# A change to a kernel

A Trainium2 kernel in raw Bass. Each change is traced through the code before it is run; then its result is given, and at the end why.

## The inputs

From the reference program:

~~~python
D_MODEL = 2048
BATCH = 1
SEQ = 256
DEPTH = 1
GRID_W = 64
CTX_LEN = 256
NA_HEADS = 8
NA_HEAD_DIM = 128
NA_WIDTH = NA_HEADS * NA_HEAD_DIM
NA_WIN_ROWS = 8
NA_WIN_COLS = 16
DIFF_HEADS = 8
DIFF_HEAD_DIM = 64
DIFF_V_DIM = 2 * DIFF_HEAD_DIM
DIFF_QK_WIDTH = DIFF_HEADS * 2 * DIFF_HEAD_DIM
DIFF_V_WIDTH = DIFF_HEADS * DIFF_V_DIM
N_QKV = 3 * NA_WIDTH + 2 * DIFF_QK_WIDTH + DIFF_V_WIDTH
N_GATE = 2 * D_MODEL
D_FF = 5632
CONV_WIDTH = 3
Q_BLOCK = 128
ROPE_BASE = 10000.0
EPS = 1e-6
kernel_name = "hybrid_natten_diffattn_convffn_dit_block"
_drawn_inputs = setup_inputs
def setup_inputs(seed: int = 0) -> dict:
    key = jax.random.key(seed)
    ks = jax.random.split(key, 24)
    f = jnp.float32
    nrm = lambda k, shp, s: jax.random.normal(k, shp, f) * s
    return {
        "x": nrm(ks[0], (BATCH, SEQ, D_MODEL), 1.0),
        "c": nrm(ks[1], (BATCH, D_MODEL), 1.0),
        "ctx": nrm(ks[2], (BATCH, CTX_LEN, D_MODEL), 1.0),
        "c_ctx": nrm(ks[3], (D_MODEL,), 1.0),
        "ada_w": nrm(ks[4], (DEPTH, D_MODEL, 6 * D_MODEL), 0.5 * D_MODEL ** -0.5),
        "ada_b": nrm(ks[5], (DEPTH, 6 * D_MODEL), 0.02),
        "norm1_g": 1.0 + nrm(ks[6], (DEPTH, D_MODEL), 0.05),
        "w_in": nrm(ks[7], (DEPTH, D_MODEL, N_QKV + N_GATE), D_MODEL ** -0.5),
        "na_rpb": nrm(ks[8], (DEPTH, NA_HEADS, 2 * NA_WIN_ROWS - 1, 2 * NA_WIN_COLS - 1), 0.1),
        "diff_lambda": nrm(ks[9], (DEPTH, 4, DIFF_HEAD_DIM), 0.1),
        "diff_norm_g": 1.0 + nrm(ks[10], (DEPTH, DIFF_V_DIM), 0.05),
        "w_branch_a": nrm(ks[11], (DEPTH, NA_WIDTH, D_MODEL), NA_WIDTH ** -0.5),
        "w_branch_b": nrm(ks[12], (DEPTH, DIFF_V_WIDTH, D_MODEL), DIFF_V_WIDTH ** -0.5),
        "w_out": nrm(ks[13], (DEPTH, D_MODEL, D_MODEL), D_MODEL ** -0.5),
        "norm2_g": 1.0 + nrm(ks[14], (DEPTH, D_MODEL), 0.05),
        "ffn_w_up": nrm(ks[15], (DEPTH, D_MODEL, 2 * D_FF), D_MODEL ** -0.5),
        "ffn_conv_w": nrm(ks[16], (DEPTH, CONV_WIDTH, 2 * D_FF), CONV_WIDTH ** -0.5),
        "ffn_conv_b": nrm(ks[17], (DEPTH, 2 * D_FF), 0.02),
        "ffn_w_down": nrm(ks[18], (DEPTH, D_FF, D_MODEL), D_FF ** -0.5),
        "final_norm_g": 1.0 + nrm(ks[19], (D_MODEL,), 0.05),
    }
def setup_inputs(seed=0):
    import zlib
    import numpy as np
    out = dict(_drawn_inputs(seed))
    spreads = {}
    factors = {'norm1_g': 8.0,
     'na_rpb': 8.0,
     'diff_lambda': 8.0,
     'diff_norm_g': 7.314,
     'norm2_g': 3.541,
     'ffn_conv_b': 8.0}
    for name, (base, spread) in spreads.items():
        noise = np.random.default_rng([zlib.crc32(name.encode()), seed]).standard_normal(out[name].shape)
        drawn = base * np.exp(spread * noise) if base else spread * noise
        out[name] = __import__('jax').numpy.asarray(drawn.astype(out[name].dtype))
    for name, factor in factors.items():
        out[name] = (out[name] * factor).astype(out[name].dtype)
    return out
~~~

## The kernel

This version passes the check below. Parts that the changes do not touch are left out, as marked.

~~~python
import math
from contextlib import ExitStack
import numpy as np
import concourse.bass as bass
from concourse import mybir
F32 = mybir.dt.float32
F32R = mybir.dt.float32r
ACT = mybir.ActivationFunctionType
ALU = mybir.AluOpType
AX = mybir.AxisListType
P = 128
D = 2048
SEQ = 256
GRID_W = 64
ROWS = SEQ // GRID_W
HEADS = 8
HD = 128
WIDTH = HEADS * HD
WIN_ROWS = 8
# ... lines 20 to 28 stand in the diff
EPS = 1e-6
LAMBDA_INIT = 0.8 - 0.6 * math.exp(0.0)
NA_SCALE = HD ** -0.5
DIFF_SCALE = MAP_DIM ** -0.5
MASKED = -1e30
KC = D // P
TOK = SEQ // P
UNIT = 1024
GROUP = 512
TILES = GROUP // P
SLOTS = 8
SPLIT_SLOTS = 4
ADA_SLOTS = 4
FF_TILES = D_FF // P
FF_GROUPS = D_FF // GROUP
QA, KA, VA, QB, KB, VB = (n * WIDTH for n in range(6))
GATE_A = 6 * WIDTH
GATE_B = GATE_A + D
JOB_NA = 8
JOB_DIFF = 14
JOB_MERGE = 20
JOB_OUT = 32
JOB_UP = 36
JOB_DOWN = JOB_UP + 2 * FF_GROUPS
PROJECTIONS = [("k", KA), ("k", KA + GROUP), ("v", VA), ("v", VA + GROUP), ("q", QA), ("q", QA + GROUP),
               ("k", KB), ("k", KB + GROUP), ("v", VB), ("v", VB + GROUP), ("q", QB), ("q", QB + GROUP)]
FIRST_HALF = [("ada", block, kc) for block in (0, 2) for kc in range(KC)]
SECOND_HALF = [("ada", block, kc) for block in (1, 3) for kc in range(KC)]
HEAD = (FIRST_HALF + SECOND_HALF[0:10] + [("k", 0)] + SECOND_HALF[10:17] + [("k", 1)] + SECOND_HALF[17:24]
        + [("k", 2)] + SECOND_HALF[24:32] + [("k", s) for s in range(3, SLOTS)])
K_UNITS = [HEAD.index(("k", s)) for s in range(SLOTS)]
ADA_BLOCKS = (0, 2, 1, 3)
BLOCK_ENDS = [HEAD.index(("ada", block, KC - 1)) for block in ADA_BLOCKS]
MID = len(FIRST_HALF) - 1
TURN_AFTER = {-1: (0,), 0: (1,), 1: (2,), 4: (3,), 5: (4,), 12: (5, 6), 21: (7,)}
MODULATE_AFTER = {8: (0, 1), 9: (2,), 10: (3, 4), 16: (5, 6), 25: (7,)}
SPLIT_AFTER = {8: (0,), 9: (1,), 10: (2,), 11: (3,), 12: (4,), 16: (5,), 17: (6,), 25: (7,)}
TURN_BANKS = [0, 1, 2, 6, 7, 6, 7, 4, 4, 6, 7, 5, 4, 6, 7, 5]
ADA_JOBS = [9, 9, 10, 10, 11, 11, 12, 13, 14, 14, 15, 15, 16, 16, 17, 17]
ADA_GROUPS = len(ADA_JOBS)
ADA_BEFORE_NA = sum(j < JOB_DIFF for j in ADA_JOBS)
ADA_FIRST_COL = 2 * D
C_IDENT, C_ROT, C_COS, C_SIN, C_MASK, C_SEL = 0, 128, 256, 512, 768, 832
C_ALL = 834
V_C, V_CC, V_ADAB, V_N1, V_N2, V_CONV, V_CONVB, V_DNG = 0, 16, 32, 128, 144, 160, 424, 512
V_ALL = 513
def shape_constants():
    k = np.zeros((P, C_ALL), np.float32)
    k[:, C_IDENT:C_IDENT + P] = np.eye(P)
    quarter = MAP_DIM // 4
    for m in range(P // MAP_DIM):
        for pair in range(2):
            a = m * MAP_DIM + 2 * pair * quarter
# ... lines 82 to 84 left out
    t = np.arange(SEQ)
    inv = (np.float32(10000.0) ** (-np.arange(quarter, dtype=np.float32) / np.float32(quarter))).astype(np.float32)
    ang_r = (t // GRID_W).astype(np.float32)[:, None] * inv[None]
    ang_c = (t % GRID_W).astype(np.float32)[:, None] * inv[None]
    ang = np.concatenate([ang_r, ang_r, ang_c, ang_c], axis=1).T
    k[:, C_COS:C_COS + SEQ] = np.tile(np.cos(ang), (2, 1))
    k[:, C_SIN:C_SIN + SEQ] = np.tile(np.sin(ang), (2, 1))
    col = np.arange(P) % GRID_W
    start = np.clip(col - WIN_COLS // 2, 0, GRID_W - WIN_COLS)[:, None]
    key = np.arange(GRID_W)[None]
    k[:, C_MASK:C_MASK + GRID_W] = np.where((key >= start) & (key < start + WIN_COLS), 0.0, MASKED)
    k[0:2, C_SEL] = 1.0
    k[2:4, C_SEL + 1] = 1.0
    return k
def block_program(nc, x, c, ctx, c_ctx, ada_w, ada_b, norm1_g, w_in, na_rpb, diff_lambda, diff_norm_g,
                  w_branch_a, w_branch_b, w_out, norm2_g, ffn_w_up, ffn_conv_w, ffn_conv_b, ffn_w_down,
                  final_norm_g, constants, out):
    base = nc.sbuf_base + (-nc.sbuf_base) % 64
    kb = 1024
    def place(name, at, shape, dtype=F32):
        return nc.alloc_sbuf_tensor_at(name, shape, dtype, offset=base + at)
    raw = place("raw", 0, [P, SLOTS, UNIT])
    w_hi = place("w_hi", 32 * kb, [P, SPLIT_SLOTS, UNIT], F32R)
    w_lo = place("w_lo", 48 * kb, [P, SPLIT_SLOTS, UNIT], F32R)
    lat, con = 64 * kb, 96 * kb
    hT = place("hT", lat, [P, 2, 2, KC, SEQ], F32R)
    junk = place("junk", lat, [P, D])
    h2T = place("h2T", lat, [P, KC, 2, SEQ], F32R)
    aT_hi = place("aT_hi", con, [P, HEADS, SEQ], F32R)
    aT_lo = place("aT_lo", con + 8 * kb, [P, HEADS, SEQ], F32R)
    bT_hi = place("bT_hi", con + 16 * kb, [P, HEADS, SEQ], F32R)
    bT_lo = place("bT_lo", con + 24 * kb, [P, HEADS, SEQ], F32R)
    rope_tmp = place("rope_tmp", con + 16 * kb, [P, 2, 2, SEQ])
    g2_rows = place("g2_rows", con, [P, D])
    final_rows = place("final_rows", con + 8 * kb, [P, D])
    conv_in = place("conv_in", con + 16 * kb, [P, TILES, SEQ])
    conv_gate = place("conv_gate", con + 20 * kb, [P, TILES, SEQ])
    conv_up = place("conv_up", con + 24 * kb, [P, TILES, SEQ])
    arena = 128 * kb
    tokens = place("tokens", arena, [P, 2 * TOK, D])
    modulated = place("modulated", arena + 32 * kb, [P, 4, 2, SEQ])
# ... lines 126 to 132 stand in the diff
    g1_rows = place("g1_rows", arena + 32 * kb, [P, D])
    y = place("y", arena + 40 * kb, [P, TOK, GROUP])
    x2_normed = place("x2_normed", arena, [P, TOK, D])
    modulated2 = place("modulated2", arena + 16 * kb, [P, 4, 2, SEQ])
    hidden = place("hidden", arena, [P, FF_TILES, SEQ])
    att = 172 * kb
    aT = place("aT", att, [P, HEADS, SEQ])
    diff_o = place("diff_o", att, [P, HEADS * TOK, HD])
    ada_acc = place("ada_acc", att + 8 * kb, [P, 2, GROUP])
    ada_raw = place("ada_raw", att + 12 * kb, [P, ADA_SLOTS, 2, GROUP])
    mod_rows = place("mod_rows", att, [4, 2 * D])
    x2 = place("x2", att, [P, TOK, D])
    tmp = 192 * kb
    param_rows = place("param_rows", tmp, [P, 6, P])
    scores = place("scores", tmp, [P, 3, 2 * SEQ])
    na_pT = place("na_pT", tmp + 6 * kb, [P, 2 * TOK, P])
    diff_e = place("diff_e", tmp, [P, 2, 2, 2 * SEQ])
    diff_sq = place("diff_sq", tmp, [P, HEADS * TOK, HD])
    bT = place("bT", tmp, [P, HEADS, SEQ])
    sig_a = place("sig_a", tmp, [P, TOK, GROUP])
    sig_b = place("sig_b", tmp + 4 * kb, [P, TOK, GROUP])
    f_hi = place("f_hi", tmp, [P, SPLIT_SLOTS, SEQ], F32R)
    f_lo = place("f_lo", tmp + 4 * kb, [P, SPLIT_SLOTS, SEQ], F32R)
    squares_out = place("squares_out", lat, [P, UNIT])
    final_tmp = place("final_tmp", con + 16 * kb, [P, TOK, D])
    at = 200 * kb
    def keep(name, shape, dtype=F32):
        nonlocal at
        t = place(name, at, shape, dtype)
        at += (4 * int(np.prod(shape[1:])) + 31) // 32 * 32
        return t
    consts = keep("consts", [P, C_ALL])
    vecs = keep("vecs", [P, V_ALL])
    c_parts = keep("c_parts", [P, 4 * KC + P], F32R)
    silu_c = keep("silu_c", [P, 2 * KC])
    exp_c = keep("exp_c", [P, 2 * KC])
    gain1 = keep("gain1", [P, 2, KC])
    shift1 = keep("shift1", [P, 2, KC])
    mod = keep("mod", [P, 4 * ADA_GROUPS])
    gain2 = keep("gain2", [P, KC])
    ones = keep("ones", [P, 1])
    rms1 = keep("rms1", [P, 2 * TOK])
    row_max = keep("row_max", [P, 3, 2])
    row_sum = keep("row_sum", [P, 3, 2])
    lam = keep("lam", [P, 2])
    warm = keep("warm", [P, 1])
    rms_o = keep("rms_o", [P, HEADS * TOK])
    dng = keep("dng", [P, 1])
    ssq2 = keep("ssq2", [P, TOK, 4])
    rms2 = keep("rms2", [P, TOK])
    ssq3 = keep("ssq3", [P, TOK, 2])
# ... lines 184 to 192 stand in the diff
            return es.enter_context(nc.semaphore(name))
        def sems(name, n):
            return [sem(f"{name}{i}") for i in range(n)]
        raw_landed = sems("raw_landed", SLOTS)
        hi_ready = sems("hi_ready", SLOTS)
        lo_ready = sems("lo_ready", SLOTS)
        used = sems("used", SLOTS)
        ident_landed = sem("ident_landed")
        consts_landed = sem("consts_landed")
        rows_landed = sem("rows_landed")
        rows2_landed = sem("rows2_landed")
        tokens_landed = sem("tokens_landed")
        vecs_turned = sem("vecs_turned")
        vecs_ready = sem("vecs_ready")
        exp_c_ready = sem("exp_c_ready")
        start_dve = sem("start_dve")
        ones_ready = sem("ones_ready")
        c_ready = sem("c_ready")
        lam_landed = sem("lam_landed")
        lam_step = sem("lam_step")
        lam_exp = sem("lam_exp")
        lam_ready = sem("lam_ready")
        squares1 = sem("squares1")
        rms1_step = sem("rms1_step")
        normed1 = sem("normed1")
        mod_rows_ready = sem("mod_rows_ready")
        mod_cols_ready = sem("mod_cols_ready")
        mod1_step = sem("mod1_step")
        mod1_ready = sem("mod1_ready")
        tokens_turned = sem("tokens_turned")
        modulated_ready = sem("modulated_ready")
        hT_hi_ready = sem("hT_hi_ready")
        hT_ready = sem("hT_ready")
        ada_landed = sems("ada_landed", ADA_SLOTS)
        ada_summed = sem("ada_summed")
        mod_summed = sem("mod_summed")
        mod_ready = sem("mod_ready")
        half_read = sem("half_read")
# ... lines 231 to 236 stand in the diff
        na_scored = sem("na_scored")
        na_ctx_scaled = sem("na_ctx_scaled")
        na_biased = sem("na_biased")
        na_max = sem("na_max")
        na_exp = sem("na_exp")
        na_recip = sem("na_recip")
        na_probs = sem("na_probs")
        na_turned = sem("na_turned")
        na_pT_ready = sem("na_pT_ready")
        na_summed = sem("na_summed")
        na_out = sem("na_out")
        aT_hi_ready = sem("aT_hi_ready")
        aT_ready = sem("aT_ready")
        rotated = sem("rotated")
        rope_cos = sem("rope_cos")
        rope_sin = sem("rope_sin")
        roped = sem("roped")
        df_scored = sem("df_scored")
        df_max = sem("df_max")
        df_bias = sem("df_bias")
        df_exp = sem("df_exp")
        df_recip = sem("df_recip")
        df_lam = sem("df_lam")
        df_first = sem("df_first")
        df_probs = sem("df_probs")
        df_turned = sem("df_turned")
        df_pT_ready = sem("df_pT_ready")
        df_summed = sem("df_summed")
        df_out = sem("df_out")
        o_step = sem("o_step")
        o_normed = sem("o_normed")
        o_turned = sem("o_turned")
        bT_scaled = sem("bT_scaled")
        bT_hi_ready = sem("bT_hi_ready")
        bT_ready = sem("bT_ready")
        g1_spread = sem("g1_spread")
        g1_ready = sem("g1_ready")
        sig_a_ready = sem("sig_a_ready")
        sig_b_ready = sem("sig_b_ready")
        y_a = sem("y_a")
        y_b = sem("y_b")
        y_ready = sem("y_ready")
# ... lines 279 to 338 left out
        def _(sp):
            def load(j, s, src, parts=2):
                if not is_first(j):
                    sp.wait_ge(lo_ready[s], j)
                dst = raw[:, s, :].rearrange("p (a n) -> p a n", a=parts)
                sp.dma_start(dst, src).then_inc(raw_landed[s], 16)
# ... lines 345 to 347 left out
            for u, (kind, *unit) in enumerate(HEAD):
# ... lines 349 to 354 left out
                if u == SLOTS:
                    sp.dma_start(consts[:, P:C_ALL], constants[:, P:C_ALL]).then_inc(consts_landed, 16)
                if u == BLOCK_ENDS[0]:
                    sp.dma_start(tokens[:, 0:TOK, :],
                                 x[0].rearrange("(t p) n -> p t n", p=P)).then_inc(tokens_landed, 16)
                    sp.dma_start(tokens[:, TOK:2 * TOK, :],
                                 ctx[0].rearrange("(t p) n -> p t n", p=P)).then_inc(tokens_landed, 16)
            for n, (_, col) in list(enumerate(PROJECTIONS))[1:]:
                for s in range(SLOTS):
                    load(JOB_NA + n, s, w_in_v[:, 2 * s:2 * s + 2, col:col + GROUP])
            with sp.Fori(1, D // GROUP + 1) as g:
                jobs = [sp.snap(3 * g + (JOB_MERGE - 3 + n)) for n in range(3)]
                cols = [g * GROUP + (col - GROUP) for col in (GATE_A, GATE_B, 0)]
                for n in range(2):
                    for s in range(SLOTS):
                        load(jobs[n], s, w_in_v[:, 2 * s:2 * s + 2, bass.ds(cols[n], GROUP)])
                col = cols[2]
                for s in range(SLOTS):
                    src = (pa_v, pb_v)[s // 4]
                    load(jobs[2], s, src[:, 2 * (s % 4):2 * (s % 4) + 2, bass.ds(col, GROUP)])
            with sp.Fori(1, D // GROUP + 1) as g:
                job, col = sp.snap(g + (JOB_OUT - 1)), g * GROUP - GROUP
                for s in range(SLOTS):
                    load(job, s, out_v[:, 2 * s:2 * s + 2, bass.ds(col, GROUP)])
            with sp.Fori(1, FF_GROUPS + 1) as g:
                jobs = [sp.snap(2 * g + (JOB_UP - 2 + half)) for half in range(2)]
                cols = [g * GROUP + (half * D_FF - GROUP) for half in range(2)]
                for half in range(2):
                    for s in range(SLOTS):
                        load(jobs[half], s, up_v[:, 2 * s:2 * s + 2, bass.ds(cols[half], GROUP)])
            with sp.Fori(1, FF_GROUPS) as g:
                job = sp.snap(g + (JOB_DOWN - 1))
                rows = [TILES * g + (t - TILES) for t in range(TILES)]
                for s in range(SLOTS):
                    load(job, s, down_v[:, bass.ds(rows[s // 2], 1), UNIT * (s % 2):UNIT * (s % 2) + UNIT],
                         parts=1)
            for s in range(SLOTS):
                row, half = FF_TILES - TILES + s % TILES, s // TILES
                load(JOB_DOWN + FF_GROUPS - 1, s, down_v[:, row:row + 1, UNIT * half:UNIT * (half + 1)], parts=1)
            for t, half, ready, count in ((0, 0, out_ready, 1), (0, 1, out_ready, 2), (1, 0, out1_ready, 1),
                                          (1, 1, out_ready, 3)):
                at = slice(half * UNIT, (half + 1) * UNIT)
                sp.wait_ge(ready, count)
                sp.dma_start(out[0, t * P:(t + 1) * P, at], final_tmp[:, t, at]).then_inc(out_stored, 16)
# ... lines 399 to 405 stand in the diff
                for pair in range(KC // 2):
                    if not (skip_wait and pair < ADA_SLOTS):
                        pool.wait_ge(ada_summed, KC * g + 2 * (pair - ADA_SLOTS + 1))
                    pool.dma_start(ada_raw[:, pair % ADA_SLOTS, :, :],
# ... lines 410 to 446 stand in the diff
            pool.wait_ge(mod_ready, ADA_GROUPS)
            pool.wait_ge(bT_ready, 1)
            pool.dma_start(x2[:], x[0].rearrange("(t p) n -> p t n", p=P)).then_inc(x2_landed, 16)
            pool.wait_ge(used[7], JOB_OUT)
            pool.dma_start(final_rows[:], final_norm_g.rearrange("(a n) -> a n", a=1).to_broadcast([P, D]))\
                .then_inc(final_landed, 16)
        @block.scalar
        def _(act):
            def round_hi(j, s):
                act.wait_ge(raw_landed[s], 16 * j + 16)
                if s >= SPLIT_SLOTS:
                    act.wait_ge(used[s - SPLIT_SLOTS], j + 1)
                elif not is_first(j):
                    act.wait_ge(used[s + SPLIT_SLOTS], j)
                act.copy(w_hi[:, s % SPLIT_SLOTS, :], raw[:, s, :]).then_inc(hi_ready[s], 1)
            def warm_up(func):
                act.activation(warm[:], ones[:], func)
            act.wait_ge(ones_ready, 1)
            warm_up(ACT.Exp)
            act.wait_ge(vecs_ready, 1)
            act.activation(exp_c[:], vecs[:, V_C:V_C + 2 * KC], ACT.Exp, scale=-1.0).then_inc(exp_c_ready, 1)
            def read_mod_rows(i):
                u, block, b = BLOCK_ENDS[i], ADA_BLOCKS[i], 4 + 2 * (i % 2)
                act.wait_ge(used[u % SLOTS], u // SLOTS + 1)
                act.copy(mod_rows[:, block * UNIT:(block + 1) * UNIT].rearrange("p (a n) -> p a n", a=2),
                         ps[0:4, b:b + 2, :]).then_inc(mod_rows_ready, 1)
            def modulate(kc):
                act.wait_ge(mod1_ready, kc // 8 + 1)
                act.wait_ge(tokens_turned, kc + 1)
                if kc >= 4:
                    act.wait_ge(hT_ready, kc - 3)
                for st in range(2):
                    act.activation(modulated[:, kc % 4, st, :], ps[:, TURN_BANKS[kc], st * SEQ:(st + 1) * SEQ],
                                   ACT.Identity, bias=shift1[:, st, kc:kc + 1],
                                   scale=gain1[:, st, kc:kc + 1]).then_inc(modulated_ready, 1)
            def read_result(j):
                kind, col = PROJECTIONS[j - JOB_NA]
                g = (col // GROUP) % 2
                b = 4 * (j % 2)
                act.wait_ge(used[7], j + 1)
# ... lines 487 to 503 left out
            for u in range(len(HEAD)):
                round_hi(u // SLOTS, u % SLOTS)
                if 3 <= u < 3 + len(other_rows):
                    dst, src = other_rows[u - 3]
                    act.dma_start(dst, src).then_inc(rows2_landed, 16)
# ... lines 509 to 552 left out
            def na_exponent(n):
                act.wait_ge(na_max, n + 1)
                act.activation(scores[:, n % 3, :], scores[:, n % 3, :], ACT.Exp, bias=row_max[:, n % 3, 0:1],
                               accum_out=row_sum[:, n % 3, 0:1]).then_inc(na_exp, 1)
            N = HEADS * TOK
# ... lines 558 to 572 left out
            for j in range(JOB_DIFF, JOB_MERGE):
                for s in range(SLOTS):
# ... lines 575 to 578 left out
                    if s == 4 and j == JOB_MERGE - 1:
                        act.wait_ge(na_out, HEADS * TOK)
# ... lines 581 to 583 left out
            def df_exponents(n):
# ... lines 585 to 587 left out
                for m in range(2):
                    act.activation(diff_e[:, n % 2, m, :], ps[:, 2 * (n % 2) + m, :], ACT.Exp,
                                   bias=row_max[:, n % 3, m:m + 1], scale=DIFF_SCALE,
# ... lines 591 to 621 left out
            def turn_hi(g):
                act.wait_ge(y_turned, g + 1)
                act.copy(yT_hi[:, bass.ds(g * TILES, TILES), :],
# ... lines 625 to 677 left out
            def modulate2(m):
# ... lines 679 to 681 left out
                for h in range(2):
                    kc = 2 * m + h
                    act.activation(modulated2[:, m % 4, h, :], ps[:, 4 + m % 4, h * SEQ:(h + 1) * SEQ],
                                   ACT.Identity, bias=mod[:, KC + kc:KC + kc + 1],
# ... lines 686 to 696 left out
            def conv_middle(n, tile, dst):
                act.wait_ge(up_read, n + 1)
                for t in range(TILES):
                    act.activation(dst[:, t, :], conv_in[:, t, :], ACT.Identity,
                                   bias=vecs[:, bass.ds(tile + (V_CONVB + t), 1)],
                                   scale=vecs[:, bass.ds(tile + (V_CONV + 88 + t), 1)]).then_inc(conv_mid, 1)
# ... lines 703 to 730 left out
            def f_high(i, t, first):
                if not first:
                    act.wait_ge(used[2 * t + 1], i + JOB_DOWN)
                act.copy(f_hi[:, t:t + 1, :], hidden[:, bass.ds(TILES * i + t, 1), :])\
# ... lines 735 to 766 left out
        def _(dve):
# ... lines 768 to 783 left out
            step(dve.tensor_scalar(exp_c[:], exp_c[:], 1.0, None, ALU.add))
            step(dve.reciprocal(exp_c[:], exp_c[:]))
            step(dve.tensor_tensor(silu_c[:], vecs[:, V_C:V_C + 2 * KC], exp_c[:], ALU.mult))
# ... lines 787 to 791 left out
            def modulation1(half):
# ... lines 793 to 795 left out
                def spread(v):
                    return vecs[:, v + half * n:v + (half + 1) * n].unsqueeze(1).to_broadcast([P, 2, n])
                dve.wait_ge(mod_cols_ready, half + 1)
                dve.wait_ge(vecs_ready, 4)
                dve.tensor_tensor(shift1[:, :, at], sums[:, 0], spread(V_ADAB), ALU.add).then_inc(mod1_step, 1)
                dve.tensor_tensor(gain1[:, :, at], sums[:, 1], spread(V_ADAB + KC), ALU.add)\
                    .then_inc(mod1_step, 1)
                dve.wait_ge(mod1_step, 2 * half + 2)
                dve.scalar_tensor_tensor(gain1[:, :, at], gain1[:, :, at], 1.0, spread(V_N1), ALU.add, ALU.mult)\
# ... lines 805 to 811 left out
            def ada_step(g, kc):
                slot, turns = kc // 2 % ADA_SLOTS, KC // 2 // ADA_SLOTS
                dve.wait_ge(ada_landed[slot], 16 * (turns * g + kc // 2 // ADA_SLOTS + 1))
                raw_columns = ada_raw[:, slot, kc % 2, :]
                acc = ada_acc[:, g % 2, :]
                if kc == 0:
                    if g >= 2:
                        dve.wait_ge(mod_summed, g - 1)
                    dve.tensor_scalar(acc, raw_columns, silu_c[:, 0:1], None, ALU.mult)\
                        .then_inc(ada_summed, 1)
                else:
                    dve.wait_ge(ada_summed, KC * g + kc)
                    dve.scalar_tensor_tensor(acc, raw_columns, silu_c[:, kc:kc + 1], acc,
                                             ALU.mult, ALU.add).then_inc(ada_summed, 1)
            def read_mod(j):
                groups = ada_groups(j - 1)
                if groups:
                    first, n = 4 * groups[0], 4 * len(groups)
                    dve.wait_ge(mod_summed, groups[-1] + 1)
                    dve.tensor_tensor(mod[:, first:first + n], ps[:, ada_bank(j), 0:n],
                                      vecs[:, V_ADAB + 2 * KC + first:V_ADAB + 2 * KC + first + n],
                                      ALU.add).then_inc(mod_ready, len(groups))
            def read_result(j):
# ... lines 835 to 841 left out
                dve.tensor_tensor(q, q, ps[:, b:b + 4, SEQ:2 * SEQ], ALU.add).then_inc(q_read, 1)
# ... lines 843 to 847 left out
            for u in range(len(HEAD)):
                split_lo(u // SLOTS, u % SLOTS)
                if u == 5:
                    dve.wait_ge(lam_landed, 16)
                    for m in range(2):
                        dve.tensor_tensor_reduce(lam_prod[:, m, :], lam_in[:, 2 * m * MAP_DIM:(2 * m + 1) * MAP_DIM],
                                                 lam_in[:, (2 * m + 1) * MAP_DIM:(2 * m + 2) * MAP_DIM], 1.0, 0.0,
                                                 ALU.mult, ALU.add, lam[:, m:m + 1]).then_inc(lam_step, 1)
                    dve.wait_ge(lam_exp, 1)
                    step(dve.tensor_tensor(lam[:, 0:1], lam[:, 1:2], lam[:, 0:1], ALU.subtract))
                    dve.tensor_scalar(lam[:, 0:1], lam[:, 0:1], -LAMBDA_INIT, None, ALU.add).then_inc(lam_ready, 1)
                if u == BLOCK_ENDS[0] + 1:
                    dve.wait_ge(vecs_turned, 2)
                    dve.tensor_copy(vecs[:, 2 * KC:512], ps[:, 6, 2 * KC:512]).then_inc(vecs_ready, 1)
                    dve.tensor_copy(vecs[:, 512:513], ps[:, 7, 88:89]).then_inc(vecs_ready, 1)
                    dve.wait_ge(vecs_ready, 3)
                    dve.tensor_scalar(dng[:], vecs[:, V_DNG:V_DNG + 1], 1.0 - LAMBDA_INIT, None, ALU.mult)\
                        .then_inc(vecs_ready, 1)
                if u == BLOCK_ENDS[0] + 10:
                    dve.wait_ge(squares1, 4)
                    dve.tensor_scalar(rms1[:], rms1[:], 1.0 / D, EPS, ALU.mult, ALU.add).then_inc(rms1_step, 1)
                if u == BLOCK_ENDS[0] + 11:
                    dve.wait_ge(rms1_step, 2)
                    dve.reciprocal(rms1[:], rms1[:]).then_inc(rms1_step, 1)
                    dve.wait_ge(rms1_step, 3)
                if BLOCK_ENDS[0] + 11 <= u <= BLOCK_ENDS[0] + 14:
                    t = u - (BLOCK_ENDS[0] + 11)
                    dve.tensor_scalar(tokens[:, t, :], tokens[:, t, :], rms1[:, t:t + 1], None, ALU.mult)\
                        .then_inc(normed1, 1)
                if u == MID + 7:
                    modulation1(0)
                for kc in SPLIT_AFTER.get(u - MID, ()):
                    split_modulated(kc)
                if u == K_UNITS[6]:
                    modulation1(1)
                    for kc in range(8, 11):
                        split_modulated(kc)
            split_modulated(11)
            split_modulated(12)
            split_lo(JOB_NA + 1, 0)
            split_modulated(13)
            split_modulated(14)
            split_lo(JOB_NA + 1, 1)
            split_modulated(15)
            for j in range(JOB_NA + 1, JOB_DIFF):
                for s in range(SLOTS):
                    if s == 3:
                        read_mod(j)
                    if j > JOB_NA + 1 or s >= 2:
                        split_lo(j, s)
                    if s == 3:
                        read_result(j - 1)
# ... lines 900 to 910 stand in the diff
                dve.wait_ge(na_scored, n + 1)
# ... lines 912 to 918 stand in the diff
                dve.tensor_reduce(row_max[:, n % 3, 0:1], scores[:, n % 3, :], AX.X, ALU.max, negate=True)\
                    .then_inc(na_max, 1)
            def na_result(n):
                h, t = divmod(n, TOK)
                dve.wait_ge(na_summed, n + 1)
                dve.tensor_copy(aT[:, h, t * P:(t + 1) * P], ps[:, 4 + n % 2, 0:P]).then_inc(na_out, 1)
            N = HEADS * TOK
            dve.wait_ge(ada_summed, KC * ADA_BEFORE_NA)
            na_bias(0)
            na_bias(1)
            read_result(JOB_DIFF - 1)
            for n in range(N):
                dve.wait_ge(na_exp, n + 1)
                dve.reciprocal(row_sum[:, n % 3, 0:1], row_sum[:, n % 3, 0:1]).then_inc(na_recip, 1)
                dve.wait_ge(na_recip, n + 1)
                dve.tensor_scalar(scores[:, n % 3, :], scores[:, n % 3, :], row_sum[:, n % 3, 0:1], None, ALU.mult)\
                    .then_inc(na_probs, 1)
                if n + 2 < N:
                    na_bias(n + 2)
                if n >= 1:
                    na_result(n - 1)
            na_result(N - 1)
            cos = consts[:, C_COS:C_COS + SEQ].unsqueeze(1).to_broadcast([P, 2, SEQ])
            sin = consts[:, C_SIN:C_SIN + SEQ].unsqueeze(1).to_broadcast([P, 2, SEQ])
            def rope(n):
                t, h, b = rotation(n)
                x = t[:, h:h + 2, 0:SEQ]
                dve.wait_ge(rotated, n + 1)
                if n >= 2:
                    dve.wait_ge(roped, n - 1)
                dve.tensor_tensor(rope_tmp[:, n % 2, :, :], ps[:, b, :].rearrange("p (a q) -> p a q", a=2), sin,
                                  ALU.mult).then_inc(rope_sin, 1)
                dve.tensor_tensor(x, x, cos, ALU.mult).then_inc(rope_cos, 1)
                dve.wait_ge(rope_sin, n + 1)
                dve.wait_ge(rope_cos, n + 1)
                dve.tensor_tensor(x, x, rope_tmp[:, n % 2, :, :], ALU.add).then_inc(roped, 1)
            for j in range(JOB_DIFF, JOB_MERGE):
                for s in range(SLOTS):
                    if s == (3 if j > JOB_DIFF else 0):
                        read_mod(j)
                    if j > JOB_DIFF or s >= SPLIT_SLOTS - 1:
# ... lines 960 to 973 left out
            def df_maxima(n):
# ... lines 975 to 978 left out
                dve.tensor_scalar(row_max[:, n % 3, :], row_max[:, n % 3, :], DIFF_SCALE, None, ALU.mult)\
# ... lines 980 to 984 left out
            for n in range(N):
# ... lines 986 to 988 left out
                dve.tensor_scalar(row_sum[:, n % 3, 1:2], row_sum[:, n % 3, 1:2], lam[:, 0:1], None, ALU.mult)\
                    .then_inc(df_lam, 1)
                dve.tensor_scalar(diff_e[:, n % 2, 0, :], diff_e[:, n % 2, 0, :], row_sum[:, n % 3, 0:1], None,
                                  ALU.mult).then_inc(df_first, 1)
                dve.wait_ge(df_lam, n + 1)
                dve.wait_ge(df_first, n + 1)
                dve.scalar_tensor_tensor(diff_e[:, n % 2, 0, :], diff_e[:, n % 2, 1, :], row_sum[:, n % 3, 1:2],
                                         diff_e[:, n % 2, 0, :], ALU.mult, ALU.add).then_inc(df_probs, 1)
# ... lines 997 to 1001 left out
            dve.tensor_tensor(diff_sq[:], diff_o[:], diff_o[:], ALU.mult).then_inc(o_step, 1)
            dve.wait_ge(o_step, 1)
            dve.tensor_reduce(rms_o[:], diff_sq[:], AX.X, ALU.add).then_inc(o_step, 1)
            dve.wait_ge(o_step, 2)
            dve.tensor_scalar(rms_o[:], rms_o[:], 1.0 / HD, EPS, ALU.mult, ALU.add).then_inc(o_step, 1)
# ... lines 1007 to 1011 left out
            dve.tensor_tensor(diff_o[:], diff_o[:], rms_o[:].unsqueeze(2).to_broadcast([P, HEADS * TOK, HD]),
                              ALU.mult).then_inc(o_normed, 1)
# ... lines 1014 to 1019 left out
            def merge_y(g, n):
# ... lines 1021 to 1025 left out
                dve.tensor_tensor(y[:], ps[:, 4:6, :], sig_a[:], ALU.mult).then_inc(y_a, 1)
                dve.tensor_tensor(sig_b[:], ps[:, 6:8, :], sig_b[:], ALU.mult).then_inc(y_b, 1)
                dve.wait_ge(y_a, n)
                dve.wait_ge(y_b, n)
                dve.tensor_tensor(y[:], y[:], sig_b[:], ALU.add).then_inc(y_ready, 1)
            def turn_lo(g):
                dve.wait_ge(yT_hi_ready, g + 1)
                dve.tensor_tensor(yT_lo[:, bass.ds(g * TILES, TILES), :],
                                  ps[:, 4:6, :].rearrange("p a (b q) -> p (a b) q", b=2),
                                  yT_hi[:, bass.ds(g * TILES, TILES), :], ALU.subtract).then_inc(yT_ready, 1)
# ... lines 1036 to 1051 left out
            def add_out(g):
# ... lines 1053 to 1058 left out
                for t in range(TOK):
# ... lines 1060 to 1063 left out
                    dve.tensor_tensor(sig_a[:, t, :], ps[:, 2 * g + t, :], g1_rows[:, at], ALU.mult)\
                        .then_inc(out_gated, 1)
                    dve.wait_ge(out_gated, TOK * g + t + 1)
                    dve.tensor_tensor(x2[:, t, at], x2[:, t, at], sig_a[:, t, :], ALU.add).then_inc(x2_added, 1)
# ... lines 1068 to 1081 left out
            dve.tensor_scalar(gain2[:], mod[:, 2 * KC:3 * KC], 1.0, None, ALU.add).then_inc(gain2_ready, 1)
            dve.wait_ge(gain2_ready, 1)
            dve.tensor_tensor(gain2[:], gain2[:], vecs[:, V_N2:V_N2 + KC], ALU.mult).then_inc(gain2_ready, 1)
            dve.wait_ge(squares2, 4 * TOK)
            dve.tensor_reduce(rms2[:], ssq2[:], AX.X, ALU.add).then_inc(rms2_step, 1)
            dve.wait_ge(rms2_step, 1)
            dve.tensor_scalar(rms2[:], rms2[:], 1.0 / D, EPS, ALU.mult, ALU.add).then_inc(rms2_step, 1)
# ... lines 1089 to 1091 left out
            for g in range(4):
                for t in range(TOK):
                    dve.tensor_scalar(x2_normed[:, t, g * GROUP:(g + 1) * GROUP],
                                      x2[:, t, g * GROUP:(g + 1) * GROUP], rms2[:, t:t + 1], None, ALU.mult)\
# ... lines 1096 to 1108 left out
            def conv_sum(n, b):
                dve.wait_ge(up_half_read, n + 1)
                dve.tensor_tensor(conv_in[:], conv_in[:], ps[:, b:b + 4, SEQ:2 * SEQ], ALU.add)\
                    .then_inc(up_read, 1)
            def conv_sides(n, tile, dst):
                dve.wait_ge(conv_mid, TILES * n + TILES)
                for t in range(TILES):
                    dve.scalar_tensor_tensor(dst[:, t, 1:SEQ], conv_in[:, t, 0:SEQ - 1],
                                             vecs[:, bass.ds(tile + (V_CONV + t), 1)],
                                             dst[:, t, 1:SEQ], ALU.mult, ALU.add).then_inc(conv_left, 1)
                dve.wait_ge(conv_left, TILES * n + TILES)
                for t in range(TILES):
                    ins = dve.scalar_tensor_tensor(dst[:, t, 0:SEQ - 1], conv_in[:, t, 1:SEQ],
                                                   vecs[:, bass.ds(tile + (V_CONV + 176 + t), 1)],
                                                   dst[:, t, 0:SEQ - 1], ALU.mult, ALU.add)
# ... lines 1124 to 1130 left out
            def up_steps(i, s):
# ... lines 1132 to 1136 left out
                if s == 5:
                    dve.wait_ge(conv_done, n + 1)
                    dve.wait_ge(gate_done, i + 1)
                    dve.tensor_tensor(hidden[:, bass.ds(TILES * i, TILES), :], conv_gate[:], conv_up[:], ALU.mult)\
# ... lines 1141 to 1152 left out
            def down_job(i, first, last=False):
                for s in range(SLOTS):
                    split_lo(i + JOB_DOWN, s)
                    t = s if last else s // 2
                    if (last and s < TILES) or (not last and s % 2 == 0):
                        dve.wait_ge(f_hi_ready, TILES * i + t + 1)
                        dve.tensor_tensor(f_lo[:, t:t + 1, :], hidden[:, bass.ds(TILES * i + t, 1), :],
# ... lines 1160 to 1162 left out
            def add_down(half):
                at = slice(half * UNIT, (half + 1) * UNIT)
                for t in range(TOK):
# ... lines 1166 to 1171 left out
                    dve.tensor_tensor(final_tmp[:, t, at], ps[:, b:b + 2, :].rearrange("p a n -> p (a n)"),
                                      g2_rows[:, at], ALU.mult).then_inc(out3_gated, 1)
                    dve.wait_ge(out3_gated, 2 * half + t + 1)
                    dve.tensor_tensor(x2[:, t, at], x2[:, t, at], final_tmp[:, t, at], ALU.add)\
                        .then_inc(x3_ready, 1)
            def weigh(half, t):
                at = slice(half * UNIT, (half + 1) * UNIT)
                dve.wait_ge(x3_ready, TOK * half + t + 1)
                dve.tensor_tensor(final_tmp[:, t, at], x2[:, t, at], final_rows[:, at], ALU.mult)\
# ... lines 1181 to 1192 left out
            for t in range(TOK):
                factor = rms3[:, t:t + 1]
                dve.wait_ge(squares3, TOK + t + 1)
                dve.tensor_reduce(factor, ssq3[:, t, :], AX.X, ALU.add).then_inc(rms3_step, 1)
                dve.wait_ge(rms3_step, 4 * t + 1)
                dve.tensor_scalar(factor, factor, 1.0 / D, EPS, ALU.mult, ALU.add).then_inc(rms3_step, 1)
# ... lines 1199 to 1203 left out
                for half in ((0, 1), (1,))[t]:
                    part = final_tmp[:, t, half * UNIT:(half + 1) * UNIT]
                    dve.tensor_scalar(part, part, factor, None, ALU.mult).then_inc(out_ready, 1)
        @block.tensor
        def _(pe):
# ... lines 1209 to 1214 left out
            pe.transpose(ps[:, 5, 0:2 * KC], param_rows[0:2 * KC, 0, :], consts[0:2 * KC, 0:2 * KC])\
# ... lines 1216 to 1223 left out
            def mod_cols(block, b):
                for n in range(block * KC // 2, (block + 1) * KC // 2):
                    mm = pe.matmul(ps[:, b, 2 * n:2 * n + 2], mod_rows[:, n * P:(n + 1) * P],
                                   consts[0:4, C_SEL:C_SEL + 2], start=True, stop=True)
# ... lines 1228 to 1253 left out
            for u, (kind, *unit) in enumerate(HEAD):
# ... lines 1255 to 1276 left out
                if u == BLOCK_ENDS[0]:
                    pe.wait_ge(rows2_landed, 128)
                    pe.transpose(ps[:, 6, V_ADAB:V_ADAB + P], param_rows[:, 1, :], ident)
                    for tap in range(TAPS):
                        pe.transpose(ps[:, 6, V_CONV + 88 * tap:V_CONV + 88 * (tap + 1)], param_rows[0:88, 2 + tap, :],
                                     consts[0:88, 0:88])
                    pe.transpose(ps[:, 6, V_CONVB:V_CONVB + 88], param_rows[0:88, 5, :], consts[0:88, 0:88])
                    pe.transpose(ps[:, 7, 0:89], param_rows[0:89, 5, :], consts[0:89, 0:89]).then_inc(vecs_turned, 1)
# ... lines 1285 to 1334 left out
            def na_scores(n):
                h, t = divmod(n, TOK)
                if n >= 2:
                    pe.wait_ge(na_biased, n - 1)
# ... lines 1339 to 1390 left out
            def rotate(n):
                t, h, b = rotation(n)
                for i in range(2):
                    mm = pe.matmul(ps[:, b, i * SEQ:(i + 1) * SEQ], consts[:, C_ROT:C_ROT + P], t[:, h + i, 0:SEQ],
# ... lines 1395 to 1399 left out
            N = HEADS * TOK
# ... lines 1401 to 1461 left out
            def spread(n, col, b):
                for kc in range(KC):
                    mm = pe.matmul(ps[:, b + kc // 4, (kc % 4) * P:(kc % 4 + 1) * P],
                                   mod[:, col + kc:col + kc + 1].to_broadcast([P, P]), ident,
# ... lines 1466 to 1474 left out
            def merge_group(g, first):
# ... lines 1476 to 1478 left out
                for s in range(SLOTS):
                    take(j, s)
                    moving_weights(s, (0, 1), tok(0), tok(1), (2 * s, 2 * s + 1), KC - 1).then_inc(used[s], 1)
                    if s == 5 and first:
                        pe.wait_ge(o_normed, 1)
                        for n in range(HEADS * TOK):
# ... lines 1485 to 1504 left out
                for s in range(SLOTS):
                    take(j + 2, s)
                    kcs = (2 * (s % 4), 2 * (s % 4) + 1)
                    if s < 4:
                        mm = moving_weights(s, (4, 5), part(aT_hi), part(aT_lo), kcs, HEADS - 1)
                    else:
                        mm = moving_weights(s, (6, 7), part(bT_hi), part(bT_lo), kcs, HEADS - 1)
# ... lines 1512 to 1596 left out
_INS = ["x", "c", "ctx", "c_ctx", "ada_w", "ada_b", "norm1_g", "w_in", "na_rpb", "diff_lambda", "diff_norm_g",
        "w_branch_a", "w_branch_b", "w_out", "norm2_g", "ffn_w_up", "ffn_conv_w", "ffn_conv_b", "ffn_w_down",
        "final_norm_g"]
def kernel(**inputs):
# ... lines 1601 to 1604 left out
    for name in _INS:
        a = np.ascontiguousarray(inputs[name])
        arrays[f"in_{name}"] = a
        args.append(nc.dram_tensor(f"in_{name}", a.shape, F32, kind="ExternalInput").ap())
    arrays["in_constants"] = shape_constants()
    args.append(nc.dram_tensor("in_constants", (P, C_ALL), F32, kind="ExternalInput").ap())
    result = nc.dram_tensor("out_0", (1, SEQ, D), F32, kind="ExternalOutput").ap()
# ... lines 1612 to 1614 left out
~~~

## The check

Each version is built for the chip and then run in the instruction-level simulator with its race detector on. The run must end, and the outputs must be finite and agree with the reference within bounds. A version can fail by a data race, a semaphore race, a deadlock, NaN or inf, wrong values, a read of memory that it has not written, or a refusal by the build. The simulator fills memory that was never written with NaN and refuses most reads of bytes that still belong to an earlier tile. The race detector takes semaphore waits and drains, with what follows from them, as order. Queue order serves between TensorE's matmuls and transposes, except in the row-tile case below; on another engine it does not order a compute instruction's write after an earlier compute instruction's read, whatever the distance. It also counts as data races, when nothing orders them, two engines on one PSUM bank and 32-partition quadrant, reads included; two matmuls from different row tiles of one tiling mode into one bank and quadrant; and two Pool instructions in which different Q7 cores both read or both write the same 16 partitions, the cores being counted from each operand's start partition. A wait on an engine's compute instruction covers its earlier compute instructions. Most reads of SBUF or PSUM bytes last written under another tensor's name are refused, padding included.

## Change 1, to the kernel above

~~~diff
--- before.py
+++ after.py
@@ -20,9 +20,9 @@
 WIN_COLS = 16
 RPB_ROWS = 2 * WIN_ROWS - 1
 RPB_COLS = 2 * WIN_COLS - 1
-RPB_MARGIN = WIN_COLS
-RPB_BLOCK = GRID_W * GRID_W + 2 * RPB_MARGIN
-ZERO_PARTS = 8
+PAD_ROW = 2 * GRID_W
+PAD_AT = GRID_W - WIN_COLS
+NEAR = ROWS + 2
 MAP_DIM = 64
 D_FF = 5632
 TAPS = 3
@@ -126,7 +126,7 @@
     kT = place("kT", arena, [P, HEADS, 2 * SEQ])
     v_sb = place("v_sb", arena + 16 * kb, [P, 2 * TOK, WIDTH])
     qT = place("qT", arena + 32 * kb, [P, HEADS, SEQ])
-    bias = place("bias", arena + 40 * kb, [P, 2, TOK * SEQ])
+    bias = place("bias", arena + 40 * kb, [P, 2, NEAR * GRID_W])
     diff_pT = place("diff_pT", arena + 40 * kb, [P, 2, 2 * TOK, P])
     yT_hi = place("yT_hi", arena, [P, KC, SEQ], F32R)
     yT_lo = place("yT_lo", arena + 16 * kb, [P, KC, SEQ], F32R)
@@ -184,9 +184,9 @@
     rms3 = keep("rms3", [P, TOK])
     lam_in = place("lam_in", lat + 8 * kb, [P, 4 * MAP_DIM])
     lam_prod = place("lam_prod", lat + 9 * kb, [P, 2, MAP_DIM])
-    zeros = place("zeros", arena + 40 * kb, [HEADS * RPB_ROWS, RPB_BLOCK // ZERO_PARTS])
+    pad_rows = place("pad_rows", arena + 40 * kb, [HEADS * RPB_ROWS, PAD_ROW])
     ident = consts[:, C_IDENT:C_IDENT + P]
-    rpb_grid = nc.dram_tensor("rpb_grid", [HEADS * RPB_ROWS, RPB_BLOCK], F32)
+    rpb_pad = nc.dram_tensor("rpb_pad", [HEADS * RPB_ROWS, PAD_ROW], F32)
     ps = nc.alloc_psum_tensor("ps", [P, 8, GROUP], F32)
     with ExitStack() as es:
         def sem(name):
@@ -231,6 +231,7 @@
         kv_read = sem("kv_read")
         q_read = sem("q_read")
         zeros_ready = sem("zeros_ready")
+        rpb_landed = sem("rpb_landed")
         padded = sem("padded")
         bias_landed = sems("bias_landed", 2)
         bias_ready = sem("bias_ready")
@@ -399,7 +400,7 @@
             sp.wait_ge(out_stored, 16 * 2 * TOK)
         @block.gpsimd
         def _(pool):
-            pool.memset(zeros[:], 0.0).then_inc(zeros_ready, 1)
+            pool.memset(pad_rows[:], 0.0).then_inc(zeros_ready, 1)
             pool.dma_start(lam_in[:], diff_lambda.rearrange("a m d -> a (m d)").to_broadcast([P, 4 * MAP_DIM]))\
                 .then_inc(lam_landed, 16)
             def load_ada(g, skip_wait=False, between=lambda pair: None):
@@ -410,37 +411,30 @@
                                    ada_v[:, 2 * pair:2 * pair + 2, bass.ds(g * GROUP + ADA_FIRST_COL, GROUP)])\
                         .then_inc(ada_landed[pair % ADA_SLOTS], 16)
                     between(pair)
+            pool.wait_ge(zeros_ready, 1)
+            pool.dma_start(pad_rows[:, PAD_AT:PAD_AT + RPB_COLS], na_rpb[0].rearrange("h r w -> (h r) w"))\
+                .then_inc(rpb_landed, 16)
+            pool.wait_ge(rpb_landed, 16)
+            pool.dma_start(rpb_pad.ap(), pad_rows[:]).then_inc(padded, 16)
             pool.wait_ge(mod_cols_ready, 2)
-            pool.wait_ge(zeros_ready, 1)
-            pool.dma_start(rpb_grid.ap().rearrange("p (a n) -> p a n", a=ZERO_PARTS),
-                           zeros[:].unsqueeze(1)
-                           .to_broadcast([HEADS * RPB_ROWS, ZERO_PARTS, RPB_BLOCK // ZERO_PARTS]))\
-                .then_inc(padded, 16)
-            def scatter_bias(pair):
-                if pair == ADA_SLOTS - 1:
-                    pool.wait_ge(padded, 16)
-                    pool.dma_start(bass.AP(rpb_grid, RPB_MARGIN - (WIN_COLS - 1),
-                                           [[RPB_BLOCK, HEADS * RPB_ROWS], [GRID_W + 1, GRID_W], [1, RPB_COLS]]),
-                                   na_rpb[0].rearrange("h r w -> (h r) w").unsqueeze(1)
-                                   .to_broadcast([HEADS * RPB_ROWS, GRID_W, RPB_COLS])).then_inc(padded, 16)
-            load_ada(0, skip_wait=True, between=scatter_bias)
-            pool.wait_ge(padded, 32)
-            def load_bias(h, r):
-                src = bass.AP(rpb_grid, (h * RPB_ROWS + WIN_ROWS - 1 - r) * RPB_BLOCK + RPB_MARGIN,
-                              [[GRID_W, GRID_W], [RPB_BLOCK, ROWS], [1, GRID_W]])
-                dst = bias[(r % 2) * GRID_W:(r % 2 + 1) * GRID_W, h % 2,
-                           (r // 2) * SEQ:(r // 2 + 1) * SEQ].rearrange("p (a b) -> p a b", a=ROWS)
+            load_ada(0, skip_wait=True)
+            pool.wait_ge(padded, 16)
+            def load_bias(h, odd):
+                src = bass.AP(rpb_pad, (h * RPB_ROWS + WIN_ROWS - ROWS + 1 - odd) * PAD_ROW + GRID_W - 1,
+                              [[-1, GRID_W], [PAD_ROW, NEAR], [1, GRID_W]])
+                dst = bias[odd * GRID_W:(odd + 1) * GRID_W, h % 2, :].rearrange("p (a b) -> p a b", a=NEAR)
                 pool.dma_start(dst, src).then_inc(bias_landed[h % 2], 16)
             def load_first_biases(pair):
-                load_bias(pair // ROWS, pair % ROWS)
+                if pair < 4:
+                    load_bias(pair // 2, pair % 2)
             pool.wait_ge(hT_ready, KC)
             load_ada(1, between=load_first_biases)
             with pool.Fori(2, ADA_BEFORE_NA) as g:
                 load_ada(g)
             for h in range(2, HEADS):
                 pool.wait_ge(na_biased, TOK * (h - 1))
-                for r in range(ROWS):
-                    load_bias(h, r)
+                for odd in range(2):
+                    load_bias(h, odd)
             pool.wait_ge(na_out, HEADS * TOK)
             with pool.Fori(ADA_BEFORE_NA, ADA_GROUPS) as g:
                 load_ada(g)
@@ -900,11 +894,11 @@
                     ada_steps(j, s)
             for s in range(SPLIT_SLOTS - 1):
                 split_lo(JOB_DIFF, s)
-            mask = consts[:, C_MASK:C_MASK + GRID_W].unsqueeze(1).to_broadcast([P, TOK * ROWS, GRID_W])
+            mask = consts[:, C_MASK:C_MASK + GRID_W].unsqueeze(1).to_broadcast([P, NEAR, GRID_W])
             def na_bias(n):
                 h, t = divmod(n, TOK)
                 if t == 0:
-                    dve.wait_ge(bias_landed[h % 2], 64 * (h // 2 + 1))
+                    dve.wait_ge(bias_landed[h % 2], 32 * (h // 2 + 1))
                     b = bias[:, h % 2, :].rearrange("p (a b) -> p a b", b=GRID_W)
                     dve.tensor_tensor(b, b, mask, ALU.add).then_inc(bias_ready, 1)
                     dve.wait_ge(bias_ready, h + 1)
@@ -912,7 +906,8 @@
                 if n >= 3:
                     dve.wait_ge(na_turned, n - 2)
                 dve.scalar_tensor_tensor(scores[:, n % 3, 0:SEQ], ps[:, n % 2, 0:SEQ], NA_SCALE,
-                                         bias[:, h % 2, t * SEQ:(t + 1) * SEQ], ALU.mult, ALU.add)\
+                                         bias[:, h % 2, 2 * (1 - t) * GRID_W:(2 * (1 - t) + ROWS) * GRID_W],
+                                         ALU.mult, ALU.add)\
                     .then_inc(na_biased, 1)
                 dve.wait_ge(na_biased, n + 1)
                 dve.wait_ge(na_ctx_scaled, n + 1)
~~~

### Trace

1. Hunks in order.
- Constants: `RPB_MARGIN`, `RPB_BLOCK`, `ZERO_PARTS` go. `PAD_ROW` = 128, `PAD_AT` = 48 and `NEAR` = 6 come.
- `bias` shrinks from [128, 2, 512] to [128, 2, 384] at arena + 40 KiB.
- `zeros` becomes `pad_rows` [120, 128] at the same place; the DRAM `rpb_grid` becomes `rpb_pad` [120, 128].
- Semaphore `rpb_landed` is added.
- Pool: memset of `pad_rows`; two early DMAs replace the zero fill and scatter; `load_bias` takes `odd` and issues two DMAs per head.
- DVE: mask shape [128, 6, 64], landing count 32, and a shifted column slice in `na_bias`.

2. Space and aliases. `bias` is 2·384·4 = 3072 B, covering +40 to +43 KiB, inside the former 4096 B. `pad_rows` takes 512 B of that on 120 partitions. Does anything early use those bytes? `tokens` is 4·2048·4 = 32 KiB, ending at +32 KiB. `modulated` is 4·2·256·4 = 8 KiB, from +32 to +40 KiB. `qT` is 8·256·4 = 8 KiB over the same range. None reaches +40 KiB; `y` and `diff_pT` at +40 KiB belong to later phases.

3. Building `pad_rows`. `pool.memset(pad_rows[:], 0.0).then_inc(zeros_ready, 1)` writes all 120×128 elements. Then `pool.wait_ge(zeros_ready, 1)` precedes the DMA into columns 48..78, so the overlapping write is ordered. Source and destination are both [120, 31], since 8·15 = 120. `pool.wait_ge(rpb_landed, 16)` precedes the DMA that reads `pad_rows`. The Trainium skill's DMA page says two DMAs on one queue are not ordered, and that the full completion count is what shows data has landed; 16 is that full count for one DMA, and nothing else increments this semaphore. Every element read was written under `pad_rows`.

4. Leaving `pad_rows`. The DMA to `rpb_pad` adds 16 to `padded`, and `pool.wait_ge(padded, 16)` stands before any `load_bias`. This one wait covers both the DRAM read after write and the overwriting of the `pad_rows` bytes by `bias`. The old second increment to 32 vanished with the scatter, so 16 is the whole total.

5. Were the early DMAs held back by `mod_cols_ready` for a reason? That wait protects `ada_raw` (att + 12 KiB), which overlaps `mod_rows` (att, 4096·4 = 16 KiB). It still stands before `load_ada(0, ...)`. The moved DMAs touch only `pad_rows`, `na_rpb` and `rpb_pad`. The added waits are met by Pool's own memset and DMAs, so no cycle with another engine arises.

6. Source pattern of `load_bias`. Start is (15h + 8 − 4 + 1 − odd)·128 + 63 = (15h + 5 − odd)·128 + 63. Element (q, a, k) lies in row 15h + 5 − odd + a, column 63 − q + k. Columns run from 63 − 63 + 0 = 0 to 63 − 0 + 63 = 126, within 128. Relative rows run from 4 (odd = 1, a = 0) to 10 (odd = 0, a = 5), inside 0..14. The last head reaches row 115 of 120. Everything addressed was written by the full-tensor store.

7. Is the −1 step legal? It is on the DRAM side, with a contiguous last run of 64 elements and overlapping source rows; the skill allows a DMA source to repeat. The partition rule concerns the SBUF side, where dim 0 of the destination is 64 consecutive partitions and later dims are [64, 6], [1, 64] inside one 384-element row. Descriptors carry computed addresses, and all lie in bounds. The Trainium skill does not say anything on a negative DRAM step in a DMA, so some doubt about the builder stays.

8. Values by column. The old scatter put weight w at block column q + w − 15, that is, w = k − q + 15. Now column 63 − q + k = 48 + w gives w = k − q + 15, the same. For q = 0, k = 15: column 78, w = 30. For q = 63, k = 48: column 48, w = 0. Allowed keys lie within 15 of the query even with the clipped window, so they get a real weight; padding columns hold 0.0 and are masked.

9. Values by row. The old code used weight row a + 7 − r for query row r and key row a. Partition half `odd` in token tile t is query row r = 2t + odd. The new slice starts at block 2(1 − t), so key row a uses block 2 − 2t + a, hence weight row 5 − odd + 2 − 2t + a = 7 − (2t + odd) + a. This agrees. For t = 0 the slice is 128..384, for t = 1 it is 0..256; both have 256 columns and stay inside 384. Should the t = 0 and t = 1 overlap matter? Both only read `bias`, after `bias_ready` reaches h + 1.

10. First loads. `load_ada(1, between=load_first_biases)` calls it for pairs 0..7; `if pair < 4` gives (0,0), (0,1), (1,0), (1,1). Each head fills partitions 0..63 and 64..127, all 384 columns, in its slot. The mask add therefore reads only written bytes, on a view [128, 6, 64] matching `mask`. Both SBUF inputs start at partition 0.

11. Landing counts. Each head adds 2·16 = 32 to `bias_landed[h % 2]`. Waits: h = 0 needs 32, h = 1 needs 32, h = 4 needs 96 after heads 0, 2 and 4, h = 7 needs 128 after four heads. Could head h + 2 satisfy head h's wait early? For h = 2, Pool first waits `na_biased` ≥ 2, which comes after DVE passed head 0's wait. For h = 7 it waits 12, reached after heads 0..5. So fills of one slot never mix.

12. Slot reuse. The same wait covers the reads: each `scalar_tensor_tensor` increments `na_biased` on completion, so 2(h − 1) means both tiles of head h − 2 have finished, along with the earlier mask add. DVE needs head 1 for n = 2, already loaded, and head 2 for n = 4, whose load needs only n = 0, 1. No circular wait appears.

13. Leftover names: no printed line outside the diff uses `zeros`, `rpb_grid` or the removed constants. `diff_pT` later overwrites these bytes under its own name; its ordering lines are partly left out, but `bias` now covers fewer bytes than before.

14. Weighing: no ordering, index or count fault is found. The riskiest new access is the reversed read of `rpb_pad`; `pool.wait_ge(padded, 16)` orders it, and the bounds 0..126 keep it inside each padded row. The remaining doubt is acceptance of the negative step by the builder. The forecast is a pass.

Verdict before the run: it passes the check (chance of passing: 88 in 100).

### Result

The version was refused by the build.

~~~text
ValueError: I-874: neuron-cc cannot compile the DMA traced at kernel.py:426. Its source access pattern on rpb_pad is [[-1, 64], [128, 6], [1, 64]] ([step, count] in elements, after Bass reshaped it to match the other side), starting at element 703. Dim 0 has a step of -1, and only a later dim may step backwards through DRAM. Issue one DMA for each step of dim 0, or copy in forward order and reorder afterwards (a matmul with a flipped identity reverses the partitions of finite values).
  line 1608, in kernel: r = run_bass_kernel_spmd(nc, [arrays], core_ids=[0])
~~~

## Trying a fix

The build refuses the source of `load_bias`: on `rpb_pad`, dim 0 of [[-1, 64], [128, 6], [1, 64]] steps backwards. Start 703 is (0 + 8 - 4 + 1 - 0)·128 + 63, the call for head 0, `odd` 0. The change set it off with `[-1, GRID_W]`; the `odd` 1 call and all other heads share that line. A repair can supply column 63 - q + k to partition q with a forward step. With 64 copies of each padded row in DRAM, a step of 127 gives 127q + 63 + k = 128q + (63 - q + k), the same column in copy q. The store into `rpb_pad` can make the copies by repeating its source, which keeps two loads per head; one DMA for each partition would need 128 and new landing counts.

~~~diff
--- before.py
+++ after.py
@@ -187,5 +187,5 @@
     pad_rows = place("pad_rows", arena + 40 * kb, [HEADS * RPB_ROWS, PAD_ROW])
     ident = consts[:, C_IDENT:C_IDENT + P]
-    rpb_pad = nc.dram_tensor("rpb_pad", [HEADS * RPB_ROWS, PAD_ROW], F32)
+    rpb_pad = nc.dram_tensor("rpb_pad", [HEADS * RPB_ROWS, GRID_W * PAD_ROW], F32)
     ps = nc.alloc_psum_tensor("ps", [P, 8, GROUP], F32)
     with ExitStack() as es:
@@ -416,11 +416,13 @@
                 .then_inc(rpb_landed, 16)
             pool.wait_ge(rpb_landed, 16)
-            pool.dma_start(rpb_pad.ap(), pad_rows[:]).then_inc(padded, 16)
+            pool.dma_start(rpb_pad.ap().rearrange("p (a n) -> p a n", a=GRID_W),
+                           pad_rows[:].unsqueeze(1).to_broadcast([HEADS * RPB_ROWS, GRID_W, PAD_ROW]))\
+                .then_inc(padded, 16)
             pool.wait_ge(mod_cols_ready, 2)
             load_ada(0, skip_wait=True)
             pool.wait_ge(padded, 16)
             def load_bias(h, odd):
-                src = bass.AP(rpb_pad, (h * RPB_ROWS + WIN_ROWS - ROWS + 1 - odd) * PAD_ROW + GRID_W - 1,
-                              [[-1, GRID_W], [PAD_ROW, NEAR], [1, GRID_W]])
+                src = bass.AP(rpb_pad, (h * RPB_ROWS + WIN_ROWS - ROWS + 1 - odd) * GRID_W * PAD_ROW + GRID_W - 1,
+                              [[PAD_ROW - 1, GRID_W], [GRID_W * PAD_ROW, NEAR], [1, GRID_W]])
                 dst = bias[odd * GRID_W:(odd + 1) * GRID_W, h % 2, :].rearrange("p (a b) -> p a b", a=NEAR)
                 pool.dma_start(dst, src).then_inc(bias_landed[h % 2], 16)
~~~

All source steps are now forward, and offsets inside a block run from 63 to 63·127 + 126 = 8127, below 8192. The single store still adds 16 to `padded`, and each head still adds 32 to its landing semaphore, so no wait changes. The store names 120·64 = 7680 runs, as many as the removed scatter, and its repeated source follows the old zero fill. The remaining risk is a build limit or a fault hidden behind the refusal; a pass is likely. Chance of passing: 88 in 100.

The patched version passed the check.

The pass confirms that the forward step of 127 is accepted and gives values within bounds; the patched version was not run on a chip. The patch cures the fault and keeps two loads per head, the smaller `bias` and every wait. It gives up the compact `rpb_pad`: each row grows from 128 to 8192 elements, above the 4128 of the old `rpb_grid`, and the store names 7680 runs instead of 120.

## Why change 1 failed

The deciding rule comes from the message alone: neuron-cc cannot compile a DMA whose access pattern walks DRAM backwards in dim 0, while a later dim may do so. Before the change these lines were protected because the destination of the scatter and the source of the old `load_bias`, `[[GRID_W, GRID_W], [RPB_BLOCK, ROWS], [1, GRID_W]]`, stepped forward in every dim, and the source of the scatter only repeated its rows.

On a chip. The build refuses this version, so no program exists and nothing reaches a chip.

The trace in hindsight. Step 7 went wrong. It asked the right question, "Is the −1 step legal?", but answered it with rules for other matters: repeated source elements, the SBUF side's partition rule and bounds. "Descriptors carry computed addresses" was asserted without support, and lawful addresses do not show that the compiler accepts the pattern.

The code did show what was new: every pattern that the change removed stepped forward or repeated its source, so the printed lines of the passing kernel gave no evidence for a leading step of -1. Steps 7 and 14 did keep a doubt about the builder, and step 14 named this as the riskiest access. Yet its forecast of a pass rested on `pool.wait_ge(padded, 16)` and the bounds, which close ordering and range but not legality.

The deciding numbers of steps 6, 8, 9 and 11 hold on recount: columns 0..126, weight k - q + 15, block offset 2(1 - t) and 32 per head. The patched version keeps all four, with the columns now counted inside each copy of a row, and passes.

To carry over. When a DMA is rewritten to walk DRAM backwards, check which dim carries the negative step: by the message, neuron-cc refuses it on dim 0, so correct bounds and waits are not enough.
